# A change to a kernel

A Trainium2 kernel in raw Bass. Each change is traced through the code before it is run; then its result is given, and at the end why.

## The inputs

From the reference program:

~~~python
D_MODEL = 1024
BATCH = 1
SEQ = 256
DEPTH = 2
N_EVEN = (DEPTH + 1) // 2
N_ODD = DEPTH // 2
D_HYENA = D_MODEL // 2
HYENA_ORDER = 2
SHORT_CONV = 3
FILTER_EMB = 33
FILTER_ORDER = 64
DECAY_FAST_PCT = 0.3
DECAY_SLOW_PCT = 1.5
DECAY_TARGET = 1e-2
HEAD_DIM = 64
N_Q_HEADS = (D_MODEL - D_HYENA) // HEAD_DIM
N_KV_HEADS = 2
WINDOW = 128
BLOCK = 128
D_IN0 = (HYENA_ORDER + 1) * D_HYENA + (N_Q_HEADS + 2 * N_KV_HEADS) * HEAD_DIM
RWKV_HEAD = 64
RWKV_HEADS = D_MODEL // RWKV_HEAD
LORA_W = 64
LORA_A = 64
LORA_G = 160
GN_EPS = 64e-5
D_FF = 2816
NORM_EPS = 1e-6
kernel_name = 'hybrid_hyena_swa_rwkv7_macaron_encoder'
~~~

The reference program's inputs, by name, type and shape:

~~~text
x: float32 [1, 256, 1024]
ffn1_norm: float32 [2, 1024]
ffn1_wg: float32 [2, 1024, 2816]
ffn1_wu: float32 [2, 1024, 2816]
ffn1_wd: float32 [2, 2816, 1024]
mix_norm: float32 [2, 1024]
ffn2_norm: float32 [2, 1024]
ffn2_wg: float32 [2, 1024, 2816]
ffn2_wu: float32 [2, 1024, 2816]
ffn2_wd: float32 [2, 2816, 1024]
ab_w_in: float32 [1, 1024, 2304]
ab_conv_w: float32 [1, 3, 1536]
ab_conv_b: float32 [1, 1536]
hy_f1_w: float32 [1, 33, 64]
hy_f1_b: float32 [1, 64]
hy_f2_w: float32 [1, 64, 64]
hy_f2_b: float32 [1, 64]
hy_f3_w: float32 [1, 64, 64]
hy_f3_b: float32 [1, 64]
hy_f4_w: float32 [1, 64, 1024]
hy_sin_freq: float32 [1, 64]
hy_bias: float32 [1, 512]
attn_q_norm: float32 [1, 64]
attn_k_norm: float32 [1, 64]
attn_sink: float32 [1, 8]
ab_w_out: float32 [1, 1024, 1024]
rw_mu: float32 [1, 6, 1024]
rw_w_r: float32 [1, 1024, 1024]
rw_w_k: float32 [1, 1024, 1024]
rw_w_v: float32 [1, 1024, 1024]
rw_w_o: float32 [1, 1024, 1024]
rw_w0: float32 [1, 2, 1024]
rw_w1: float32 [1, 2, 1024, 64]
rw_w2: float32 [1, 2, 64, 1024]
rw_a0: float32 [1, 2, 1024]
rw_a1: float32 [1, 2, 1024, 64]
rw_a2: float32 [1, 2, 64, 1024]
rw_g1: float32 [1, 1024, 160]
rw_g2: float32 [1, 160, 1024]
rw_k_k: float32 [1, 1024]
rw_k_a: float32 [1, 1024]
rw_r_k: float32 [1, 16, 64]
rw_ln_w: float32 [1, 1024]
rw_ln_b: float32 [1, 1024]
~~~

## The kernel

This version passes the check below. Parts that the changes do not touch are left out, as marked.

~~~python
import math
from contextlib import ExitStack
import numpy as np
import concourse.bass as bass
from concourse import mybir
P = 128
C = 1024
L = 256
CT = C // P
F = 2816
FT = F // P
HT = 4
NQ, NKV, HD = 8, 2, 64
LORA_G = 160
CH = 64
NCH = L // CH
NU = 2 * NCH
BLK = CT * P
# ... lines 19 to 21 left out
IN_STEPS, OUT_STEPS, RKV_STEPS, LORA_STEPS, O_STEPS = 6, 3, 8, 2, 4
# ... lines 23 to 29 left out
S_LORA = S_RKV + RKV_STEPS
S_O = S_LORA + LORA_STEPS
S_FFN[3] = S_O + O_STEPS
STEPS = S_FFN[3] + FFN_STEPS
def blocks_in(s):
# ... lines 35 to 39 left out
    return {S_OUT + 2: 2, S_O + 3: 1}.get(s, 3)
# ... lines 41 to 49 left out
LEVELS = [2, 4, 8, 16, 32]
ARENA = 18390
_cn = [("ident", P), ("istack", CH), ("blockones", P), ("ones", P), ("sel", CT * 16), ("selt", CT * P), ("perm", P),
       ("first", 2 * CH), ("first_incl", 2 * P), ("strict_incl", 2 * P), ("level", len(LEVELS) * 2 * CH), ("reset", L)]
# ... lines 54 to 68 left out
def build(nc, io):
# ... lines 70 to 76 left out
    with ctx:
        def sb(name, shape, dt=fp32):
            return ctx.enter_context(nc.sbuf_tensor(name, shape, dt))
        def sem(name):
            return ctx.enter_context(nc.semaphore(name))
        X = sb("X", [P, CT, L])
        h_offset = nc.sbuf_base
        HH = sb("HH", [P, CT, L], f32r)
        HL = sb("HL", [P, CT, L], f32r)
        XSQ = sb("XSQ", [P, CT, L])
        raw = sb("raw", [P, 2, 3 * BLK])
# ... lines 88 to 93 stand in the diff
        prod, gs, us, sg = (work[:, n, :, :] for n in range(4))
        std = sb("std", [P, L])
        rstd = sb("rstd", [P, L])
# ... lines 97 to 102 stand in the diff
        ST = bank[2]
        DN = bank[4:8]
        def pcol(name, i=0):
            return par[:, COL[name] + i:COL[name] + i + 1]
# ... lines 107 to 112 left out
        blocks_done = sem("blocks_done")
# ... lines 114 to 127 left out
        def split_hi(act, s, width=3 * BLK, slot=None, uses=None):
            slot = s % 2 if slot is None else slot
            act.wait_ge(raw_full[slot], 16 * (s // 2 + 1) if uses is None else uses)
            act.wait_ge(blocks_done, 3 * s - 3) if not (isinstance(s, int) and s < 2) else None
# ... lines 132 to 143 left out
        def three(out_ap, lo_off, slot, xh, xl, start, stop, rows=slice(0, P), m=P, **kw):
# ... lines 145 to 156 left out
        def pe_down(pe, slot, b, par_, first, last=False):
            for m in range(CT):
                dst = DN[m // 2][:, (m % 2) * L:(m % 2) * L + L]
                w = b * BLK + m * P
                a, c_ = PH[:, par_, :], PL[:, par_, :]
                ins = three(dst, w, slot, a, c_, first and m % 2 == 0, last, skip_group_check=True)
                if last and m in (3, 5):
                    ins.then_inc(blocks_done, 1)
            ins.then_inc(blocks_done, 1)
        def pe_ffn(pe, n, s0, q0):
# ... lines 167 to 171 left out
            project(GU[0][:, 0:L], p0, 0, wait=wait_h).then_inc(blocks_done, 1)
            project(GU[0][:, L:2 * L], p0, 1).then_inc(blocks_done, 1)
            pe_stats(pe, n).then_inc(blocks_done, 1)
            def step(s, f, slot, first=False):
# ... lines 176 to 179 left out
                project(g[:, 0:L], slot, 0).then_inc(blocks_done, 1)
                project(g[:, L:2 * L], slot, 1).then_inc(blocks_done, 1)
                pe.wait_ge(pl_ready, q0 + f)
                pe_down(pe, slot, 2, (slot - p0 + 1) % 2, first)
            step(s0 + 1, 1, (p0 + 1) % 2, first=True)
# ... lines 185 to 245 left out
        def dve_ffn(dve, n, s0, q0):
# ... lines 247 to 249 left out
            def glue(f, o):
                dve.wait_ge(blocks_done, 3 * s0 + 3 * f + 2)
# ... lines 252 to 269 left out
        def dve_residual(dve, s, scale):
            for part, js in enumerate(((0, 1), (2,), (3,))):
                dve.wait_ge(blocks_done, 3 * s + part + 1)
# ... lines 273 to 281 left out
        at = [0]
# ... lines 283 to 290 left out
        UQ = place(6 * L).rearrange("p (m t) -> p m t", t=L)
# ... lines 292 to 295 left out
        at[0] = NHC + NFW + 4 * 512
        YRI = place(4 * 512).rearrange("p (i k c) -> p i k c", i=2, k=2)
        at[0] = NHC + NFW + 4 * 512
# ... lines 299 to 303 left out
        at[0] = after_u
# ... lines 305 to 331 left out
        dve_own = sem("dve_own")
# ... lines 333 to 445 left out
        def pe_mix0(pe):
            s0, n = S_IN, 1
            for m in range(18):
# ... lines 449 to 454 left out
                project(UB[m % 3][:, 0:L], s % 2, b, wait=wait).then_inc(blocks_done, 1)
# ... lines 456 to 469 left out
            for j in range(5):
                dst = (bank[3], GU[1], GU[0])[j // 2][:, (j % 2) * L:(j % 2) * L + L]
# ... lines 472 to 524 left out
        def pe_out(pe, s0):
            for m in range(CT):
# ... lines 527 to 529 left out
                dst = DN[m // 2][:, (m % 2) * L:(m % 2) * L + L]
                for k in range(CT):
                    if m == 0:
                        pe.wait_ge(mix_hl, (CT if s0 == S_O else 0) + k + 1)
                    last = three(dst, b * BLK + k * P, s % 2, HH[:, k, :], HL[:, k, :], k == 0, k == CT - 1)
                    if m == CT - 1 and k == 3:
                        last.then_inc(blocks_done, 1)
                last.then_inc(blocks_done, 1)
        def dve_out(dve, s0):
            for part, (js, done) in enumerate((((0, 1), 4), ((2,), 6), ((3,), 9))):
                dve.wait_ge(blocks_done, 3 * s0 + done)
# ... lines 541 to 587 left out
        def dve_mix0(dve, own):
            tt, stt = nc.vector.tensor_tensor, nc.vector.scalar_tensor_tensor
# ... lines 590 to 600 left out
            for m in range(18):
                if m % 3 == 0:
                    next_lo(dve, S_IN + m // 3 + 1)
                dve.wait_ge(blocks_done, 3 * S_IN + m + 1)
                dst = U3[:, m, 1:L + 1] if m < 12 else UQ[:, m - 12, :]
                tt(dst, UB[m % 3][:, 0:L], rstd[:, :], ALU.mult).then_inc(u_ready, 1)
                if 1 <= m <= 12:
                    conv(m - 1)
                if m == 12:
                    own.settle()
                    tt(UC[:, 8:12, :], UC[:, 8:12, :], UC[:, 4:8, :], ALU.mult).then_inc(z_ready, 1)
# ... lines 612 to 626 left out
            for c in range(HT):
# ... lines 628 to 635 left out
                tt(y, y, UC[:, c, :], ALU.mult).then_inc(ym_ready, 1)
# ... lines 637 to 640 left out
            for j in range(5):
# ... lines 642 to 645 left out
                else:
                    own(nc.vector.tensor_scalar(UQ[:, j, :], UQ[:, j, :], pcol("k_gain"), HD ** -0.5, ALU.mult, ALU.mult))
                    own.settle()
                    tt(KN[:, 0, :], UQ[:, j, :], src, ALU.mult).then_inc(qn_ready, 1)
            for h in range(NQ):
# ... lines 651 to 654 left out
                own(stt(out=SC[:, o, :, :], in0=dist[:, :, :], scalar=-SLOPES[h],
                        in1=DN[o][:, :].rearrange("p (a k) -> p a k", a=2), op0=ALU.mult, op1=ALU.add))
# ... lines 657 to 663 left out
                own(tt(aden, asum, aes, ALU.add))
# ... lines 665 to 677 left out
        at[0] = 0
        R, K, V = (place(CT * L) for _ in range(3))
        LW = place(2 * CT * L)
        XI4, XI5 = (LW[:, n * CT * L:(n + 1) * CT * L].rearrange("p (k t) -> p k t", t=L) for n in range(2))
        place(-(arena_offset // 4 + at[0]) % 8)
        ag_at = at[0]
        AG = place(2 * CT * L)
        mixparts = nc.alloc_sbuf_tensor_at("mixparts", [P, 2, CT, L], f32r, offset=arena_offset + 4 * ag_at)
        PARTS = [(HH, HL), (mixparts[:, 0], mixparts[:, 1])]
        h_at = at[0]
# ... lines 688 to 692 left out
        at[0] = h_at
# ... lines 694 to 696 left out
        fixed = [[scan2, 2 * CT * L, 0], [work[:, :, :, :].rearrange("p i o t -> p (i o t)"), 8 * L, 0],
                 [XSQ[:, :, :].rearrange("p k t -> p (k t)"), CT * L, 0], [arena, ARENA, at[0]]]
        odd = [[scan[:, (2 * n + 1) * 3 * BLK:(2 * n + 2) * 3 * BLK], 3 * BLK, 0] for n in range(2)]
        odd.append([raw[:, 1, :], 3 * BLK, 0])
        def splace(n, pools=None):
            for pool in pools or odd + fixed:
                if pool[2] + n <= pool[1]:
                    pool[2] += n
                    return pool[0][:, pool[2] - n:pool[2]]
            raise ValueError((n, [p[1] - p[2] for p in odd + fixed]))
        def per_unit(n=NU, w=CH, pools=None):
            return splace(n * w, pools).rearrange("p (u s) -> p u s", s=w)
        def pair(n=NU, w=CH):
            return [per_unit(n, w), per_unit(n, w, fixed)]
        CE = splace(2 * L, fixed)
        AR = [a.rearrange("p u (i t) -> p u i t", i=2) for a in pair(NU, 2 * CH)]
        BQ = pair(NU, 2 * CH)
        AQ, KTK, BTK = pair(), pair(), pair()
        VTK = pair(NCH)
        QF = per_unit(pools=fixed)
        RCH, UCH, SCH0, SCH1 = (per_unit(2, pools=fixed) for _ in range(4))
# ... lines 718 to 725 stand in the diff
        TMPK = splace(L)
        RB = TMPK
        etot = [small[:, 40:48], small[:, 48:56]]
        omk = small[:, 24:24 + CT]
        GH, GL = sb("GH", [P, 2, L], f32r), sb("GL", [P, 2, L], f32r)
        blockones, istack = ccols("blockones", P), ccols("istack", CH)
        def mask64(name, off):
            return ccols(name, CH, off).rearrange("p (o s) -> p o s", o=1).broadcast_to([P, NCH, CH])
        def mask(name, z):
            return ccols(name, P, z * P).rearrange("p (o s) -> p o s", o=1).broadcast_to([P, NCH, P])
        def by_unit(a):
            return a.rearrange("p (u t) -> p u t", t=CH)
# ... lines 738 to 748 left out
        ka_ready, c_ready, e_ready = sem("ka_ready"), sem("c_ready"), sem("e_ready")
        tm_ready, rb_ready, bo_done, bo_read = sem("tm_ready"), sem("rb_ready"), sem("bo_done"), sem("bo_read")
        kd_ready, al_ready, be_ready, vc_ready = sem("kd_ready"), sem("al_ready"), sem("be_ready"), sem("vc_ready")
# ... lines 752 to 757 stand in the diff
        gn_mean, gn_sq, gn_ss, gn_root, gn_rec, gn_bc, gn_af, gn_c = (sem(f"gn_{n}") for n in
                                                                      "mean sq ss root rec bc af c".split())
        g_done, gn_n = sem("g_done"), sem("gn_n")
# ... lines 761 to 763 left out
        def pe_mix1(pe):
# ... lines 765 to 767 left out
            for i in range(6):
                for m in range(OUTS[i]):
# ... lines 770 to 776 left out
                    project(UB[g % 3][:, 0:L], s % 2, b, inp=PARTS[i % 2], wait=wait).then_inc(blocks_done, 1)
# ... lines 778 to 782 left out
            for i in range(2):
                pe.wait_ge(lr_lo, i + 1)
                s, b = S_LORA + 1, 1 + i
                for m in range(CT):
                    for z in range(2):
# ... lines 788 to 791 left out
                        r = slice(64 * z, 64 * z + 64)
                        ins = three(UB[q % 3][:, 0:L], b * BLK + m * P, s % 2, PH[r, i, :], PL[r, i, :], True, True,
                                    rows=r)
                        if m == CT - 1 and z == 1:
                            ins.then_inc(blocks_done, 1)
# ... lines 797 to 822 left out
        def heads(dst, cols, w, x, start=True, stop=True):
            for h in range(2):
                r = slice(HD * h, HD * h + HD)
                last = nc.tensor.matmul(dst[r, cols], w[r], x[r], start=start, stop=stop)
# ... lines 827 to 832 stand in the diff
            pe.wait_ge(rb_ready, t + 1)
            nc.tensor.matmul(bank[7][:, 0:L], blockones, RB, start=True, stop=True).then_inc(bo_done, 1)
        def pe_tr(pe, t, p, n):
            if n:
# ... lines 837 to 841 left out
            for c in range(NCH if n == 0 else NU):
                last = heads(bank[7], at64(c), src[:, c], istack)
            last.then_inc(tr_done, 1)
        def pe_r(pe, t, p, i):
            for z, u in enumerate(units(i)):
                if i:
                    pe.wait_ge(s_ready, 6 * t + 2 * i)
                    pe.wait_ge(uu_ready, 4 * t + i)
                    heads(bank[4], at64(z), AR[p][:, u, 0], SCH[i % 2][:, z], stop=False)
                elif z == 0:
                    pe.wait_ge(tr_ready, 3 * t + 3)
                    pe.wait_ge(t_ready, 12 * t + 12)
                    pe.wait_ge(a_ready, 2 * t + 2)
                last = heads(bank[4], at64(z), BQ[p][:, u, 0:CH], VTK[p][:, u % NCH], start=i == 0)
# ... lines 856 to 861 stand in the diff
        def pe_s(pe, t, p, i):
            if i == NCH - 1:
                return
            pe.wait_ge(uu_ready, 4 * t + i + 1)
            for z, u in enumerate(units(i)):
                dst, cols = bank[4], at64(4 + z)
                if i:
                    heads(dst, cols, istack, SCH[i % 2][:, z], stop=False)
                heads(dst, cols, KTK[p][:, u], VTK[p][:, u % NCH], start=i == 0, stop=False)
                last = heads(dst, cols, BTK[p][:, u], UCH[:, z], start=False)
            last.then_inc(s_done, 1)
        def pe_y(pe, t, p, i):
# ... lines 874 to 876 left out
            for z, u in enumerate(units(i)):
                c = u % NCH
                heads(bank[6], at64(c), VTK[p][:, c], BQ[p][:, u, CH:P], start=i == 0 and z == 0, stop=False)
                if i:
                    heads(bank[6], at64(c), SCH[i % 2][:, z], AR[p][:, u, 1], start=False, stop=False)
                last = heads(bank[6], at64(c), UCH[:, z], AQ[p][:, u], start=False, stop=i == NCH - 1 and z == 1)
            last.then_inc(y_done, 1)
        ZBANK, DBANK, BQBANK = (bank[0], bank[3]), (bank[1], bank[2]), (bank[5], bank[7])
        def pe_tile(pe, t, p, chunks, ahead):
# ... lines 886 to 889 left out
            if not (isinstance(t, int) and t == 0):
                pe.wait_ge(t_ready, 12 * t)
            for z in range(2):
                for c in range(NCH):
                    u = z * NCH + c
                    last = heads(DBANK[z], at64(c, P), beta[:, u], both(p, u))
                last.then_inc(aq_done, 1)
            for z in range(2):
                for c in range(NCH):
                    u = z * NCH + c
                    last = heads(ZBANK[z], at64(c), AR[p][:, u, 0], beta[:, u])
# ... lines 901 to 905 left out
            for z in range(2):
                for c in range(NCH):
                    u = z * NCH + c
                    last = heads(BQBANK[z], at64(c, P), kappa[:, u], both(p, u))
                last.then_inc(bq_done, 1)
            for n in range(len(LEVELS)):
                step = chunks and n < NCH
                if step:
                    pe_r(pe, t - 1, q, n)
                for z in range(2):
# ... lines 916 to 922 stand in the diff
                if step:
                    pe_u(pe, t - 1, n)
# ... lines 925 to 934 stand in the diff
                            pe_tr(pe, t, p, 0)
                        if step:
                            pe_s(pe, t - 1, q, n)
                        if n == 3:
                            if step:
# ... lines 940 to 942 left out
                if step and n < 3:
                    pe_y(pe, t - 1, q, n)
        def tile_of(a, j, z=0, n=1):
            return a[:, bass.ds(z * CT * L + j * L, L)]
        def act_operands(act, t, part):
            A, cp = nc.scalar.activation, ACT.Copy
            if part == 0:
                if not (isinstance(t, int) and t == 0):
                    act.wait_ge(al_ready, 2 * t)
                for z in range(2):
                    last = A(KAT[:, z * L:(z + 1) * L], tile_of(AG, t, z), ACT.Identity,
                             bias=small[:, bass.ds(24 + t, 1)], scale=par[:, bass.ds(COL["k_a"] + t, 1)])
                last.then_inc(ka_ready, 1)
            elif part == 1:
                if not (isinstance(t, int) and t == 0):
                    act.wait_ge(tr_done, 3 * t - 2)
                A(VC[:, :, :], tile_of(V, t).rearrange("p (c s) -> p c s", c=NCH), cp).then_inc(vc_ready, 1)
# ... lines 960 to 962 left out
                A(E1[:, :], CE[:, :], ACT.Exp, scale=-DECAY).then_inc(e_ready, 1)
                A(E3[:, :], CI[:, :], ACT.Exp, scale=DECAY).then_inc(e_ready, 1)
            elif part == 2:
                act.wait_ge(kd_ready, t + 1)
                A(E2[:, :], CI[:, :], ACT.Exp, scale=-DECAY).then_inc(e_ready, 1)
        def act_etot(act, t, p):
            A = nc.scalar.activation
            ci = CI[:, :].rearrange("p (z c t) -> p z c t", z=2, c=NCH)
            for z in range(2):
                last = A(etot[p][:, z * NCH:(z + 1) * NCH], ci[:, z, :, (CH - 1) if z == 0 else 0], ACT.Exp, scale=-DECAY)
            last.then_inc(e_ready, 1)
        def act_tr(act, t, p, n):
            act.wait_ge(tr_done, 3 * t + n + 1)
            dst = (VTK, KTK, BTK)[n][p]
            src = bank[7][:, 0:(NCH if n == 0 else NU) * CH].rearrange("p (c s) -> p c s", s=CH)
            nc.scalar.activation(dst[:, :, :], src, ACT.Copy).then_inc(tr_ready, 1)
        def act_s(act, t, p, i):
# ... lines 980 to 982 left out
            for z, u in enumerate(units(i)):
                nc.scalar.activation(SCH[(i + 1) % 2][:, z, :], bank[4][:, at64(4 + z)], ACT.Copy, scale=etot[p][:, u:u + 1])\
                    .then_inc(s_ready, 1)
        def act_tile(act, t, p, chunks, ahead):
            A, cp, q = nc.scalar.activation, ACT.Copy, 1 - p
            for z in range(2):
                act.wait_ge(a_done, 2 * t + z + 1)
                A(ABD[:, z], z_bank(z), cp).then_inc(abd_ready, 1)
            if ahead:
                act_operands(act, t + 1, 0)
            if chunks:
                act.wait_ge(e_ready, 4 * t)
            for n in range(len(LEVELS)):
# ... lines 996 to 1002 stand in the diff
                    act_s(act, t - 1, q, n)
                if ahead and n in (1, 2):
# ... lines 1005 to 1010 stand in the diff
            tt, z2 = nc.vector.tensor_tensor, slice(L, 2 * L)
            if not (isinstance(t, int) and t == 0):
                dve.wait_ge(e_ready, 4 * t)
                dve.wait_ge(al_ready, 2 * t)
            for z in range(2):
                own(nc.vector.tensor_tensor_scan(out=(CI if z == 0 else CE)[:, z * L:(z + 1) * L], data0=ccols("reset", L),
                                                 data1=tile_of(LW, t, z), initial=0.0, op0=ALU.mult, op1=ALU.add))
            own.settle()
            own(tt(CE[:, 0:L], CI[:, 0:L], tile_of(LW, t, 0), ALU.subtract))
            p1 = CE[:, z2].rearrange("p (c t) -> p c t", c=NCH)
            own(nc.vector.tensor_copy(small[:, 32:36], p1[:, :, CH - 1]))
            own.settle()
            own(tt(p1, small[:, 32:36].rearrange("p (c o) -> p c o", o=1).broadcast_to([P, NCH, CH]), p1, ALU.subtract))
            own.settle()
            tt(CI[:, z2], CE[:, z2], tile_of(LW, t, 1), ALU.add).then_inc(c_ready, 1)
        def dve_kb(dve, own, t, p):
            tt = nc.vector.tensor_tensor
# ... lines 1028 to 1030 left out
            for z in range(2):
                own(tt(BB[p][:, z * L:(z + 1) * L], tile_of(AG, t, z), tile_of(KK, t), ALU.mult))
                ins = tt(KD[p][:, z * L:(z + 1) * L], KAT[:, z * L:(z + 1) * L], tile_of(K, t), ALU.mult)
# ... lines 1034 to 1036 left out
        def dve_rb(dve, t):
            dve.wait_ge(tm_ready, t + 1)
            nc.vector.scalar_tensor_tensor(out=RB, in0=tile_of(R, t), scalar=par[:, bass.ds(COL["r_k"] + t, 1)], in1=TMPK,
# ... lines 1040 to 1060 left out
        def dve_uc(dve, t, i):
            dve.wait_ge(uu_done, 4 * t + i + 1)
            nc.vector.tensor_copy(UCH[:, :, :], bank[4][:, P:2 * P].rearrange("p (z v) -> p z v", z=2)).then_inc(uu_ready, 1)
        def dve_yt(dve, t):
# ... lines 1065 to 1070 stand in the diff
            def units_of(b):
                return b[:, :].rearrange("p (c s) -> p c s", c=NCH)
# ... lines 1073 to 1078 stand in the diff
                own(tt(TQ[:, z, 0], ABD[:, z], mask64("first", z * CH), ALU.mult))
                own.settle()
                tq = TQ[:, z].rearrange("p i c s -> p (i c) s")
                tt(tq, tq, eye, ALU.add).then_inc(t_ready, 1)
            if chunks:
                dve_rc(dve, t - 1, 0)
            for z in range(2):
                dve.wait_ge(bq_done, 2 * t + z + 1)
                tt(BQ[p][:, z * NCH:(z + 1) * NCH, :], units_of(BQBANK[z]), mask("strict_incl", z), ALU.mult).then_inc(a_ready, 1)
            for n in range(len(LEVELS)):
                step = chunks and n < NCH
                if step and n:
                    dve_rc(dve, t - 1, n)
                for z in range(2):
                    if z == 0 and step:
# ... lines 1094 to 1105 stand in the diff
                    dve_kb(dve, own, t + 1, q)
                if n == 3:
                    if chunks:
                        dve_yt(dve, t - 1)
                    if ahead:
                        dve_alpha(dve, t + 1, q)
                    dve_bonus(dve, t)
                if ahead and n == 4:
                    dve_rb(dve, t + 1)
        def pool_mixes(pool):
            pool.wait_ge(hx_ready, 1)
            for n in range(2):
# ... lines 1118 to 1120 left out
                for k in range(CT):
                    pool.wait_ge(pool_own, n * CT + k + 1)
                    nc.gpsimd.tensor_tensor(XI[4 + n][:, k, :], XI[4 + n][:, k, :], H[:, k, 1:L + 1], ALU.add)\
                        .then_inc(xp_ready, 1)
        def pool_last(pool):
            pool.wait_ge(hi_ready, S_O + 2)
            pool.wait_ge(lo_ready, S_O + 1)
            slot = (S_O + 1) % 2
            nc.gpsimd.tensor_tensor(WL[:, slot, :], raw[:, slot, :], WH[:, slot, :].bitcast(fp32), ALU.subtract)\
                .then_inc(lo_ready, 1)
        def pool_operands(pool, t, p, part):
            g = nc.gpsimd.tensor_tensor
            if part == 0:
                pool.wait_ge(kd_ready, t + 1)
                pool.wait_ge(e_ready, 4 * t + 2)
                g(BB[p], BB[p], E3, ALU.mult).then_inc(be_ready, 1)
            else:
                if not (isinstance(t, int) and t == 0):
                    pool.wait_ge(bo_done, t)
                g(TMPK, KD[p][:, 0:L], KD[p][:, L:2 * L], ALU.add).then_inc(tm_ready, 1)
                pool.wait_ge(tm_ready, t + 1)
                g(KD[p], KD[p], E3, ALU.mult).then_inc(be_ready, 1)
        def pool_tile(pool, t, p, ahead):
            for n in range(len(LEVELS)):
                for z in range(2):
                    if n == 0:
# ... lines 1147 to 1156 stand in the diff
            act_root(act, 4, (st_ready, 2))
            def hi(i, k):
                if i < 4:
                    act.wait_ge(xi_ready, CT * i + k + 1)
                else:
                    act.wait_ge(xp_ready, CT * (i - 4) + k + 1)
                if i >= 2 and k == 0:
                    act.wait_ge(blocks_done, 3 * s0 + FIRST[i - 2] + OUTS[i - 2])
                A(PARTS[i % 2][0][:, k, :], XI[i][:, k, :], ACT.Copy).then_inc(mx_hh, 1)
            for k in range(CT):
                hi(0, k)
            for i in range(6):
                for m in range(OUTS[i]):
                    g = FIRST[i] + m
                    if g % 3 == 0 and s0 + g // 3 + 1 < S_O:
                        next_hi(act, s0 + g // 3 + 1)
                    act.wait_ge(blocks_done, 3 * s0 + g + 1)
                    src = UB[g % 3][:, 0:L]
                    if i < 3:
                        A((R, K, V)[i][:, m * L:(m + 1) * L], src, ACT.Copy).then_inc(rkv_ready, 1)
                        hi(i + 1, m)
                    elif i == 3:
                        A(HID[:, 0, :], src, ACT.Tanh).then_inc(rkv_ready, 1)
                        act.wait_ge(rkv_ready, g + 1)
                        A(PH[:, 0, :], HID[:, 0, :], ACT.Copy).then_inc(lr_hi, 1)
                    elif i == 4:
                        A(HID[:, 1, :], src, ACT.Copy).then_inc(rkv_ready, 1)
                        act.wait_ge(rkv_ready, g + 1)
                        A(PH[:, 1, :], HID[:, 1, :], ACT.Copy).then_inc(lr_hi, 1)
                    else:
                        act.wait_ge(lr_lo, m + 1)
                        A(HID[:, m, :], src, ACT.Sigmoid).then_inc(rkv_ready, 1)
                        act.wait_ge(rkv_ready, g + 1)
                        A(GH[:, m, :], HID[:, m, :], ACT.Copy).then_inc(lr_hi, 1)
# ... lines 1191 to 1193 left out
                if i == 3:
                    act.wait_ge(mx_hl, 4 * CT)
                    for j in range(CT):
                        A(KSQ[:, j, :], K[:, j * L:(j + 1) * L], ACT.Square, scale=pcol("k_k", j)).then_inc(kk_sq, 1)
                if i == 4:
                    act.wait_ge(kk_max, 1)
                    A(RN[:, 0, :], KSQ[0:16, 0, :], ACT.Sqrt).then_inc(kk_root, 1)
            act.wait_ge(mx_hl, 6 * CT)
            q = 0
            for i, dst in enumerate((LW, AG)):
                for m in range(CT):
                    for z in range(2):
                        if m == CT - 1 and z == 1:
                            act.wait_ge(blocks_done, 3 * (S_LORA + 1) + 2 + i)
                        else:
                            act.wait_ge(lr_done, q + 1 - i)
                        A(dst[:, (z * CT + m) * L:(z * CT + m + 1) * L], UB[q % 3][:, 0:L], ACT.Sigmoid,
# ... lines 1211 to 1213 left out
            for part in range(3):
                act_operands(act, 0, part)
            act_etot(act, 0, 0)
            def act_step(t, p, c, a):
                act_tile(act, t, p, c, a)
                if not c:
                    next_hi(act, S_O)
# ... lines 1221 to 1226 left out
            next_hi(act, S_O + 1)
            act_groupnorm(act)
        def dve_mix1(dve, own):
            V_ = nc.vector
            tt, ts, stt = V_.tensor_tensor, V_.tensor_scalar, V_.scalar_tensor_tensor
# ... lines 1232 to 1244 left out
            def mix(i):
                if i:
                    dve.wait_ge(mx_hl, CT * i)
                for k in range(CT):
                    stt(out=XI[i][:, k, :], in0=XX[:, k, :], scalar=pcol("mu", MIXES[i] * CT + k), in1=H[:, k, 1:L + 1],
                        op0=ALU.mult, op1=ALU.add).then_inc(xi_ready, 1)
# ... lines 1251 to 1258 left out
            for i in range(6):
                for m in range(OUTS[i]):
# ... lines 1261 to 1263 left out
                    if i >= 3:
                        dve.wait_ge(lr_hi, g - 23)
                        hi, lo_, o = (PH, PL, i - 3) if i < 5 else (GH, GL, m)
                        tt(lo_[:, o, :], HID[:, o, :], hi[:, o, :].bitcast(fp32), ALU.subtract).then_inc(lr_lo, 1)
# ... lines 1268 to 1289 left out
            dve.wait_ge(blocks_done, 3 * S_O)
# ... lines 1291 to 1330 left out
        def dve_center(dve, js):
            for j in js:
                dve.wait_ge(gn_mean, min(2 * (j // 2) + 2, CT - 1) if j < CT - 1 else CT)
                nc.vector.scalar_tensor_tensor(out=ytile(j), in0=mean_bank(j), scalar=-1.0 / HD, in1=ytile(j),
                                               op0=ALU.mult, op1=ALU.add).then_inc(gn_c, 1)
        def pe_gate(pe, js):
            for j in js:
                pe.wait_ge(gn_c, min(2 * (j // 2) + 2, CT - 1))
                for i in range(2):
                    last = three(half_bank(MB, j), i * BLK + j * P, S_O % 2, GH[:, i, :], GL[:, i, :], i == 0, i == 1)
                    if j == CT - 1:
                        last.then_inc(blocks_done, 1)
                if j < CT - 1:
                    last.then_inc(g_done, 1)
        def pe_groupnorm(pe):
            pe.wait_ge(lo_ready, S_O + 1)
# ... lines 1347 to 1358 left out
            pe.wait_ge(lo_ready, S_O + 2)
            pe.wait_ge(gn_root, 1)
            for k in range(CT):
# ... lines 1362 to 1364 left out
                for m in range(2):
                    g = m + 2
                    last = three(half_bank(OB, m), g % 3 * BLK + k * P, (S_O + g // 3) % 2, HH[:, k, :], HL[:, k, :],
                                 k == 0 and m == 0, k == CT - 1, skip_group_check=True)
                    if k == CT - 1:
                        last.then_inc(blocks_done, 1)
            for m in range(2, CT):
                g = m + 2
                s, b = S_O + g // 3, g % 3
# ... lines 1374 to 1377 left out
                for k in range(CT):
                    last = three(half_bank(OB, m), b * BLK + k * P, s % 2, HH[:, k, :], HL[:, k, :], k == 0, k == CT - 1)
                    if m == CT - 1 and k in (2, 5):
                        last.then_inc(blocks_done, 1)
                last.then_inc(blocks_done, 1)
        def act_groupnorm(act):
            A = nc.scalar.activation
            act.wait_ge(bo_read, CT)
            for j in range(CT):
                A(K[:, j * L:(j + 1) * L], K[:, j * L:(j + 1) * L], ACT.Identity, bias=pcol("ln_b", j)).then_inc(gn_af, 1)
            act_squares_y(act, (CT - 1,))
            act.wait_ge(gn_ss, 1)
            A(RN[:, 0, :], bank[7][0:16, 0:L], ACT.Sqrt, bias=eps6[0:16, 1:2], scale=1.0 / HD).then_inc(gn_root, 1)
            for j in range(CT):
                act_mixed(act, j, CT)
            for s in (2, 3, 4):
                next_hi(act, S_O + s)
        def dve_groupnorm(dve, own):
            tt, stt = nc.vector.tensor_tensor, nc.vector.scalar_tensor_tensor
            def gated(js):
                for j in js:
                    if j < CT - 2:
                        dve.wait_ge(g_done, 2 * (j // 2) + 2)
                    else:
                        dve.wait_ge(blocks_done, 3 * S_O + 2)
# ... lines 1403 to 1405 left out
                    own(tt(k, k, half_bank(MB, j), ALU.mult))
# ... lines 1407 to 1413 left out
            for j in range(CT + 1):
                if j in (1, 2, 3):
                    gated((j + 4,))
                if j < CT:
                    own.settle()
                    dve.wait_ge(gn_bc, j + 1)
                    tt(ytile(j), ytile(j), bank[4 + j % 2][:, 0:L], ALU.mult).then_inc(gn_n, 1)
# ... lines 1421 to 1423 left out
                    tt(ymix[:, j % 2, :], ytile(j), K[:, j * L:(j + 1) * L], ALU.add).then_inc(ym_ready, 1)
                if j:
                    dve_mixed(dve, j - 1, CT)
            for s in (2, 3, 4):
                next_lo(dve, S_O + s)
            for part, (js, done) in enumerate((((0, 1), 6), ((2,), 8), ((3,), 12))):
                dve.wait_ge(blocks_done, 3 * S_O + done)
                for j in js:
                    last = tt(X[:, 2 * j:2 * j + 2, :], OB[j][:, :].rearrange("p (a n) -> p a n", a=2),
                              X[:, 2 * j:2 * j + 2, :], ALU.add)
                last.then_inc(x_ready, 1)
        @block.sync
        def _(sp):
            for dst, src in ((hcst, hconst_d), (fw, fw_d), (par[:, :], par_d), (cst[:, :], const_d), (X[:, :, :], xT)):
                sp.dma_start(dst, src).then_inc(loaded, 16)
            for s in range(2):
                sp.dma_start(raw[:, s, :], stream[s]).then_inc(raw_full[s], 16)
            def load(s, u):
                sp.dma_start(raw[:, u, :], stream[s]).then_inc(raw_full[u], 16)
# ... lines 1443 to 1448 stand in the diff
                with sp.Fori(0, n) as i:
                    for u in range(2):
                        sp.wait_ge(lo_ready, 2 * i + (first - 1 + u))
                        load(2 * i + (first + u), (first + u) % 2)
                for s in range(first + 2 * n, end):
                    sp.wait_ge(lo_ready, s - 1)
                    load(s, s % 2)
            sp.wait_ge(x_ready, 3 * len(NORM_TILES))
            sp.dma_start(out, X[:, :, :]).then_inc(stored, 16)
            sp.wait_ge(stored, 16)
        @block.tensor
        def _(pe):
# ... lines 1461 to 1469 left out
        def _(act):
# ... lines 1471 to 1485 left out
            act_mix1(act)
            act_norm_in(act, 5, ("ffn2_norm", CT))
            act_ffn(act, 5, S_FFN[3], 3 * FT)
        @block.gpsimd
# ... lines 1490 to 1495 stand in the diff
            pool_last(pool)
        @block.vector
        def _(dve):
            own = Own(dve, dve_own)
# ... lines 1500 to 1522 left out
def _consts():
# ... lines 1524 to 1528 left out
    put("istack", np.tile(np.eye(CH), (2, 1)))
    put("blockones", (r[:, None] // HD == r[None, :] // HD) * 1.0)
    put("ones", np.ones((P, P)))
    for j in range(CT):
        put("sel", (np.arange(16)[None, :] == 2 * j + r[:, None] // HD) * 1.0, 16 * j)
        put("selt", (r[:, None] == 2 * j + r[None, :] // HD) * 1.0, P * j)
    put("perm", (r[:, None] == (r[None, :] + HD) % P) * 1.0)
    t, s = np.arange(CH)[:, None], np.arange(CH)[None, :]
    for z in range(2):
        pair = (t // 2 == s // 2) & ((t > s) if z == 0 else (t < s))
        before = (s < t) if z == 0 else (s > t)
        incl = np.tile((before | (s == t)).T * 1.0, (2, 1))
        put("first", np.tile(pair * 1.0, (2, 1)), z * CH)
        put("first_incl", np.concatenate([np.tile(pair.T * 1.0, (2, 1)), incl], 1), z * P)
        put("strict_incl", np.concatenate([np.tile(before.T * 1.0, (2, 1)), incl], 1), z * P)
        for n, b in enumerate(LEVELS):
            m = (t // (2 * b) == s // (2 * b)) & ((t // b > s // b) if z == 0 else (t // b < s // b))
            put("level", np.tile(m * 1.0, (2, 1)), (z * len(LEVELS) + n) * CH)
    put("reset", np.tile((np.arange(L) % CH != 0) * 1.0, (P, 1)))
    return c
def _hconsts():
# ... lines 1550 to 1559 left out
    tt = (t.astype(f32) / f32(L - 1)).astype(f32)
    deltas = np.abs(np.linspace(math.log(1e-2) / 1.5, math.log(1e-2) / 0.3, 512).astype(f32))
    put("window", np.exp((-tt[:, None] * deltas[None, :]).astype(np.float64)))
# ... lines 1563 to 1567 left out
    feat = np.concatenate([tt[:, None], np.cos(ang), -np.sin(ang)], axis=1)
    c[:FILTER_EMB, HC["feat"]:HC["feat"] + L] = feat.T
    return c
def _blocks(i):
# ... lines 1572 to 1576 left out
    for n, (name, layer) in enumerate((("ffn1", 0), ("ffn2", 0), ("ffn1", 1), ("ffn2", 1))):
        g, u, d = (i[f"{name}_{k}"][layer] for k in ("wg", "wu", "wd"))
# ... lines 1579 to 1628 left out
def kernel(**inputs):
# ... lines 1630 to 1633 left out
    io = [nc.dram_tensor(n, a.shape, mybir.dt.float32, kind="ExternalInput").ap() for n, a in arrays.items()]
    io.append(nc.dram_tensor("out", (P, CT, L), mybir.dt.float32, kind="ExternalOutput").ap())
# ... lines 1636 to 1639 left out
~~~

## The check

Each version is built for the chip and then run in the instruction-level simulator with its race detector on. The run must end, and the outputs must be finite and agree with the reference within bounds. A version can fail by a data race, a semaphore race, a deadlock, NaN or inf, wrong values, a read of memory that it has not written, or a refusal by the build. The simulator fills memory that was never written with NaN and refuses most reads of bytes that still belong to an earlier tile. The race detector takes semaphore waits and drains, with what follows from them, as order. Queue order serves between TensorE's matmuls and transposes, except in the row-tile case below; on another engine it does not order a compute instruction's write after an earlier compute instruction's read, whatever the distance. It also counts as data races, when nothing orders them, two engines on one PSUM bank and 32-partition quadrant, reads included; two matmuls from different row tiles of one tiling mode into one bank and quadrant; and two Pool instructions in which different Q7 cores both read or both write the same 16 partitions, the cores being counted from each operand's start partition. A wait on an engine's compute instruction covers its earlier compute instructions. Most reads of SBUF or PSUM bytes last written under another tensor's name are refused, padding included.

## Change 1, to the kernel above

~~~diff
--- before.py
+++ after.py
@@ -88,6 +88,7 @@
         w_offset = nc.sbuf_base
         WH = sb("WH", [P, 2, 3 * BLK], f32r)
         WL = sb("WL", [P, 2, 3 * BLK], f32r)
+        p_offset = nc.sbuf_base
         PH = sb("PH", [P, 2, L], f32r)
         PL = sb("PL", [P, 2, L], f32r)
         work = sb("work", [P, 4, 2, L])
@@ -97,6 +98,7 @@
         par = sb("par", [P, NPAR])
         cst = sb("cst", [P, NCONST])
         scan = nc.alloc_sbuf_tensor_at("scan", [P, 4 * 3 * BLK], fp32, offset=w_offset)
+        scan3 = nc.alloc_sbuf_tensor_at("scan3", [P, 4 * L], fp32, offset=p_offset)
         scan2 = nc.alloc_sbuf_tensor_at("scan2", [P, 2 * CT * L], fp32, offset=h_offset)
         bank = [ctx.enter_context(nc.psum_tensor(f"bank{i}", [P, 512], fp32)) for i in range(8)]
         GU = bank[0:2]
@@ -718,8 +720,11 @@
         SCH = (SCH0, SCH1)
         BB, KD = ([splace(2 * L), splace(2 * L)] for _ in range(2))
         TQ = splace(2 * NU * CH).rearrange("p (z i c s) -> p z i c s", z=2, i=2, c=NCH)
-        ABD, ZB = (splace(NU * CH).rearrange("p (z c s) -> p z c s", z=2, c=NCH) for _ in range(2))
+        ABD = splace(NU * CH).rearrange("p (z c s) -> p z c s", z=2, c=NCH)
+        zpools = [[scan3, 4 * L, 0]] + odd + fixed
         XL = [splace(NU * CH).rearrange("p (z c s) -> p z c s", z=2, c=NCH) for _ in LEVELS]
+        ZB = [splace(NU * CH, zpools).rearrange("p (z c s) -> p z c s", z=2, c=NCH) for _ in LEVELS[:-1]]
+        ZB.append(splace(NU * CH // 2, zpools).rearrange("p (z c s) -> p z c s", z=2, c=NCH))
         VC = per_unit(NCH)
         E2, E3 = (splace(2 * L) for _ in range(2))
         E1, KAT = CE, E2
@@ -752,6 +757,7 @@
         tr_done, tr_ready, a_done, a_ready = sem("tr_done"), sem("tr_ready"), sem("a_done"), sem("a_ready")
         aq_done, bq_done, abd_ready = sem("aq_done"), sem("bq_done"), sem("abd_ready")
         xl_ready, z_done, zb_ready, d_done, t_ready = (sem(n) for n in "xl_ready z_done zb_ready d_done t_ready".split())
+        zb_clear, qf_ready = sem("zb_clear"), sem("qf_ready")
         r_done, r_ready, uu_done, uu_ready, y_done, s_done, s_ready = (
             sem(n) for n in "r_done r_ready uu_done uu_ready y_done s_done s_ready".split())
         yt_ready = sem("yt_ready")
@@ -827,6 +833,17 @@
             return last
         def both(p, u):
             return AR[p][:, u].rearrange("p i t -> p (i t)")
+        def side(a, n, h):
+            b = LEVELS[n]
+            return a.rearrange("p (k h b) -> p k h b", h=2, b=b)[:, :, h, :]
+        def late(z):
+            return 1 - z
+        def side_heads(dst, at, n, w, x):
+            for h in range(2):
+                r = slice(HD * h, HD * h + HD)
+                out_ = dst[r, at:at + CH // 2].rearrange("p (k b) -> p k b", b=LEVELS[n])
+                last = nc.tensor.matmul(out_, w[r], x[r], start=True, stop=True)
+            return last
         def at64(n, w=CH):
             return slice(n * w, (n + 1) * w)
         def pe_bonus(pe, t):
@@ -856,6 +873,8 @@
             last.then_inc(r_done, 1)
         def pe_u(pe, t, i):
             pe.wait_ge(r_ready, 4 * t + i + 1)
+            if i == 0:
+                pe.wait_ge(qf_ready, 2 * t + 2)
             for z, u in enumerate(units(i)):
                 last = heads(bank[4], at64(2 + z), QF[:, u], RCH[:, z])
             last.then_inc(uu_done, 1)
@@ -916,7 +935,7 @@
                     pe.wait_ge(xl_ready, 10 * t + 2 * n + z + 1)
                     pe.wait_ge(t_ready, 12 * t + 2 * n + z + 1)
                     for c in range(NCH):
-                        last = heads(ZBANK[z], at64(c), XL[n][:, z, c], TQ[:, z, 1, c])
+                        last = side_heads(ZBANK[z], c * CH // 2, n, XL[n][:, z, c], side(TQ[:, z, 1, c], n, late(z)))
                     last.then_inc(z_done, 1)
                 if n in (1, 2):
                     pe_tr(pe, t, p, n)
@@ -925,10 +944,13 @@
                 for z in range(2):
                     pe.wait_ge(zb_ready, 10 * t + 2 * n + z + 1)
                     for c in range(NCH):
-                        last = heads(DBANK[z], at64(NCH + c), TQ[:, z, 0, c], ZB[:, z, c])
+                        zb = ZB[n][:, z, c]
+                        zb = side(zb, n, late(z)) if n < len(LEVELS) - 1 else zb.rearrange("p (k b) -> p k b", k=1)
+                        last = side_heads(DBANK[z], P + c * CH // 2, n, TQ[:, z, 0, c], zb)
                     if n < len(LEVELS) - 1:
                         for c in range(NCH):
-                            last = heads(DBANK[z], at64(c), ZB[:, z, c], TQ[:, z, 0, c])
+                            last = side_heads(DBANK[z], c * CH // 2, n, ZB[n][:, z, c],
+                                              side(TQ[:, z, 0, c], n, 1 - late(z)))
                     last.then_inc(d_done, 1)
                     if z == 0:
                         if n == 0:
@@ -996,7 +1018,14 @@
                 step = chunks and n < NCH
                 for z in range(2):
                     act.wait_ge(z_done, 10 * t + 2 * n + z + 1)
-                    A(ZB[:, z], z_bank(z), cp).then_inc(zb_ready, 1)
+                    if n == 0 and t == 0 and z == 0:
+                        act.wait_ge(zb_clear, 1)
+                    zb = ZB[n][:, z].rearrange("p c s -> p (c s)")
+                    if n < len(LEVELS) - 1:
+                        zb = side(zb, n, late(z))
+                    else:
+                        zb = zb.rearrange("p (k b) -> p k b", b=LEVELS[n])
+                    A(zb, ZBANK[z][:, 0:P].rearrange("p (k b) -> p k b", b=LEVELS[n]), cp).then_inc(zb_ready, 1)
                 if n < 3:
                     act_tr(act, t, p, n)
                 if step:
@@ -1005,6 +1034,11 @@
                     act_operands(act, t + 1, n)
                 if ahead and n == 3:
                     act_etot(act, t + 1, q)
+            for z in range(2):
+                act.wait_ge(t_ready, 12 * t + 10 + z - 1)
+                keep = side(TQ[:, z, 1].rearrange("p c s -> p (c s)"), len(LEVELS) - 1, 1 - late(z))
+                A(side(QF[:, z * NCH:(z + 1) * NCH, :].rearrange("p c s -> p (c s)"), len(LEVELS) - 1, 1 - late(z)), keep, cp)\
+                    .then_inc(qf_ready, 1)
         def z_bank(z):
             return ZBANK[z][:, 0:NCH * CH].rearrange("p (c s) -> p c s", s=CH)
         def dve_prefix(dve, own, t):
@@ -1065,6 +1099,10 @@
             dve.wait_ge(y_done, 4 * t + 4)
             dve.wait_ge(rb_ready, t + 1)
             nc.vector.tensor_scalar(tile_of(R, t), bank[6][:, 0:L], 1.0, None, ALU.mult).then_inc(yt_ready, 1)
+        def both_sides(a, b, h):
+            w = NCH * CH
+            first, step = (0, w + b) if h else (b, w - b)
+            return bass.AP(a.tensor, a.offset + first, [[a.ap[0][0], P], [step, 2], [2 * b, w // (2 * b)], [1, b]])
         def dve_tile(dve, t, p, chunks, ahead, own):
             tt, q = nc.vector.tensor_tensor, 1 - p
             eye = istack.rearrange("p (o s) -> p o s", o=1).broadcast_to([P, 2 * NCH, CH])
@@ -1073,6 +1111,8 @@
             for z in range(2):
                 dve.wait_ge(aq_done, 2 * t + z + 1)
                 aq = units_of(DBANK[z])
+                if t:
+                    dve.wait_ge(qf_ready, 2 * t + z - 1)
                 own(tt(TQ[:, z, 1], aq[:, :, 0:CH], mask64("first_incl", z * P), ALU.mult))
                 own(tt(AQ[p][:, z * NCH:(z + 1) * NCH, :], aq[:, :, CH:P], mask64("first_incl", z * P + CH), ALU.mult))
                 dve.wait_ge(abd_ready, 2 * t + z + 1)
@@ -1094,12 +1134,14 @@
                         dve_uc(dve, t - 1, n)
                     dve.wait_ge(d_done, 10 * t + 2 * n + z + 1)
                     dve.wait_ge(t_ready, 12 * t + 2 * n + z + 1)
+                    b = LEVELS[n]
                     if n < len(LEVELS) - 1:
-                        tq = TQ[:, z].rearrange("p i c s -> p (i c s)")
-                        tt(tq, tq, DBANK[z][:, :], ALU.add).then_inc(t_ready, 1)
+                        tq = both_sides(TQ[:, z], b, late(z))
+                        tt(tq, tq, DBANK[z][:, 0:L].rearrange("p (i k b) -> p i k b", i=2, b=b), ALU.add).then_inc(t_ready, 1)
                     else:
-                        tt(QF[:, z * NCH:(z + 1) * NCH, :], TQ[:, z, 1],
-                           DBANK[z][:, L:2 * L].rearrange("p (c s) -> p c s", s=CH), ALU.add).then_inc(t_ready, 1)
+                        tt(side(QF[:, z * NCH:(z + 1) * NCH, :].rearrange("p u s -> p (u s)"), n, late(z)),
+                           side(TQ[:, z, 1].rearrange("p c s -> p (c s)"), n, late(z)),
+                           DBANK[z][:, P:L].rearrange("p (k b) -> p k b", b=b), ALU.add).then_inc(t_ready, 1)
                 if ahead and n == 0:
                     dve_prefix(dve, own, t + 1)
                 if ahead and n == 1:
@@ -1147,10 +1189,9 @@
                         pool.wait_ge(abd_ready, 2 * t + z + 1)
                     nc.gpsimd.tensor_tensor(XL[n][:, z], ABD[:, z], mask64("level", (z * len(LEVELS) + n) * CH), ALU.mult)\
                         .then_inc(xl_ready, 1)
-                if ahead and n == 2:
-                    pool_operands(pool, t + 1, 1 - p, 0)
-                if ahead and n == 3:
-                    pool_operands(pool, t + 1, 1 - p, 1)
+            if ahead:
+                for part in range(2):
+                    pool_operands(pool, t + 1, 1 - p, part)
         def act_mix1(act):
             s0 = S_RKV
             A = nc.scalar.activation
@@ -1443,6 +1484,7 @@
             for first, end in ((2, S_O + 1), (S_O + 1, STEPS)):
                 if first == S_O + 1:
                     sp.wait_ge(t_ready, 12 * CT)
+                    sp.wait_ge(qf_ready, 2 * CT)
                 n = (end - first) // 2
                 if n <= 0:
                     continue
@@ -1490,6 +1532,10 @@
         def _(pool):
             pool_mixes(pool)
             pool.wait_ge(kk_ready, 1)
+            pool.wait_ge(blocks_done, 3 * S_O)
+            for zb in ZB[:-1]:
+                last = nc.gpsimd.memset(zb, 0.0)
+            last.then_inc(zb_clear, 1)
             for part in range(2):
                 pool_operands(pool, 0, 0, part)
             tiles(lambda t, p, c, a: pool_tile(pool, t, p, a))
~~~

### Trace

**Step 1, the hunks in order.**
- `p_offset`, `scan3`: a [P, 1024] fp32 alias over PH and PL.
- `ZB`: becomes five per-level buffers; `zpools` puts `scan3` first.
- `zb_clear`, `qf_ready`: new semaphores.
- `side`, `late`, `side_heads`: half-column matmuls.
- `pe_u`: waits `qf_ready` at i == 0.
- `pe_tile`: Z and D products write 32 columns per chunk into ZBANK and DBANK.
- `act_tile`: strided copies into `ZB[n]`, one `zb_clear` wait, two closing copies from TQ to QF.
- `both_sides`: hand-built AP for the DVE update of half of each TQ plane; QF gets only its late side from DVE.
- `dve_tile`: waits `qf_ready` before rewriting TQ.
- `pool_tile`: both operand parts move behind the level loop.
- SP waits `qf_ready`; Pool waits `blocks_done` and clears four ZBs.

**Step 2, the alias.** PH is 2·256·4 = 2048 bytes and PL the same. `scan3` is 4·256·4 = 4096 bytes from PH's start, so it ends where PL ends. Are PH or PL still wanted when Pool clears? Their last mix1 readers are the LORA matmuls; the last of these, i=1, m=7, z=1, carries the last increment of step S_LORA+1 = S_O-1. `pool.wait_ge(blocks_done, 3 * S_O)` covers it. The gate uses GH and GL instead. Reads of ZB0 and ZB1 go through the `scan3` name, as do their memsets and ACT writes, so the name rule is met.

**Step 3, placement.** The odd pools hold 3072 floats each. odd0 takes AR, BQ, AQ, KTK (1024+1024+512+512, full). odd1 takes BTK 512, VTK 256, BB 1024, KD 1024 = 2816. odd2 takes TQ 1024, ABD 512, XL0-2 1536 = 3072. `scan2` fills at 4096 with CE and the second copies. `work` has 1280 after VTK, QF and the four small ones, and 1792 after XL3. XL4 goes to XSQ. ZB0 and ZB1 fill `scan3`; ZB2 and ZB3 take XSQ to 1536; ZB4 (256) closes odd1. VC closes `work`, E2 closes XSQ, E3 and TMPK (768 floats) go to the arena. R, K, V, LW, AG take 14336 of 18390 plus small padding; lines 694 to 696 are left out, so the total cannot be formed. Demand on these pools grew by 1792-1024 = 768 floats. Nothing printed shows an overflow.

**Step 4, the clears.** Memsets write XSQ and `scan3`. Can ACT overtake them? For t=0, n=0, z=0 ACT waits `zb_clear` 1, on the fourth memset, which covers the earlier three. PE reads the zero columns only after `zb_ready`, incremented behind that wait. Later tiles write only the same late sides, so the zeros persist. All memsets start at partition 0, so Q7 cores keep their own partitions. Other mix1 users of XSQ are in left-out lines; the kept `kk_ready` wait and the new `blocks_done` wait both precede the clears.

**Step 5, algebra at z=0.** XL has rows t late, columns s early. Z = XL.T @ TQ1 has nonzero columns only at late t, and `late(0)` = 1 picks the second half. D second = TQ0.T @ ZB needs the late columns, stored at P + 32c. D first = ZB.T @ TQ0 has nonzero columns at early s, `1 - late(z)`, stored at 32c; ZB as the stationary operand has all 64 columns, zeros included. At z=1 the mask is t//b < s//b, so late is side 0 and the TQ0 columns are side 1: mirrored correctly. The products left out are exact zeros.

**Step 6, shapes.** n=0, b=2: rhs and output are [64, 16, 2]; ACT copies [128, 64, 2] from ZBANK columns 0:128. n=2, b=8: rhs [64, 4, 8], ACT [128, 16, 8]. n=4, b=32: ZB4 per z is 4×32 and its per-chunk view is [64, 1, 32]; ACT copies [128, 4, 32]. Every column read was written by both head halves.

**Step 7, `both_sides`.** w=256. For h=1, starts are 0 and 256+b. For h=0, starts are b and w = 256. Counts at b=2 are [2],[64],[2], against DBANK 0:256 split i=2, k=64, b=2. Plane 0 receives D first and plane 1 D second. The partition step is the tensor's own row, as the Trainium skill's page on SBUF demands of dim 0, and later steps stay inside the row. One PSUM input and one SBUF input are legal for VectorE.

**Step 8, QF.** Per tile `t_ready` rises by 2+10. Level 3 gives 12t+9 and 12t+10; ACT waits exactly these, so the early TQ1 side is final. Level 4 writes no TQ. Does ACT overwrite QF while PE's `pe_u(t-1, 3)` reads it? ACT first waited `z_done` 10t+9 and 10t+10, and those matmuls follow `pe_u` at n=3 on PE. DVE's late half waits `d_done` of n=4, also later. The halves are disjoint bytes. PE reading QF of tile t-1 waits `qf_ready` 2(t-1)+2 = 2t, and `t_ready` 12t.

**Step 9, TQ reuse.** At t=1: z=0 waits 1, z=1 waits 2, matching the copies of tile 0. At t=7: 13 and 14. SP's reload of raw slot 1, which holds TQ, waits 16. No count exceeds what ACT gives.

**Step 10, symbolic t.** `t == 0` and `if t:` lack the `isinstance` guard used elsewhere; `tiles` is left out. A symbolic t that compares unequal and is truthy gives the desired waits, and an extra `zb_clear` 1 wait would be harmless.

**Step 11, Pool order.** The operands for t+1 now follow XL4 of tile t. XL needs only `abd_ready`. `kd_ready` t+2 comes from `dve_kb` at n=1, `e_ready` 4t+6 from ACT at n=1, `bo_done` t+1 from PE's bonus in tile t. DVE needs `tm_ready` t+2 only after level 4. No cycle appears. ACT's next E3 write, in tile t+1 at n=1, follows a `z_done` that needs this tile's XL, issued on Pool after those E3 reads; that chain orders it.

**Step 12, weighing.** No fault was found. The riskiest access is PE reading cleared halves of ZB in PH/PL and XSQ, closed by `pool.wait_ge(blocks_done, 3 * S_O)` and `act.wait_ge(zb_clear, 1)`. Remaining doubt lies in arena space and the symbolic tests. The forecast is a pass.

Verdict before the run: it passes the check (chance of passing: 80 in 100).

### Result

The version passed the check. It also gave the right result on a Trainium2 chip.

## Why change 1 passed

A near version failed with a data race:

~~~text
RaceCondition: Single-core race (core 0)
WRITE(raw) without proper synchronization with prior op READ(raw) which is Activation instruction #522, but this WRITE is only synchronized with Activation instructions through #521.
Prior Instruction I-8402 : ACT Activation wait:S[t_ready]>=21 out=[dt.float32@work_set+256:[[2048, 128], [64, 4], [1, 32]]] in=[dt.float32@raw_set+3328:[[6144, 128], [64, 4], [1, 32]], 0, 1, 0] func=ActivationFunctionType.Copy  update:S[qf_ready]++1
[cut]
~~~

From that version to this one:

~~~diff
--- before.py
+++ after.py
@@ -1112,4 +1112,6 @@
                 dve.wait_ge(aq_done, 2 * t + z + 1)
                 aq = units_of(DBANK[z])
+                if t:
+                    dve.wait_ge(qf_ready, 2 * t + z - 1)
                 own(tt(TQ[:, z, 1], aq[:, :, 0:CH], mask64("first_incl", z * P), ALU.mult))
                 own(tt(AQ[p][:, z * NCH:(z + 1) * NCH, :], aq[:, :, CH:P], mask64("first_incl", z * P + CH), ALU.mult))
@@ -1483,4 +1485,5 @@
                 if first == S_O + 1:
                     sp.wait_ge(t_ready, 12 * CT)
+                    sp.wait_ge(qf_ready, 2 * CT)
                 n = (end - first) // 2
                 if n <= 0:
~~~

The easiest place to break is TQ. Each tile now ends with ACT copying the settled half of `TQ[:, z, 1]` into QF. DVE rewrites that plane at the start of the next tile, before its `abd_ready` wait, and `aq_done` comes from PE matmuls that do not depend on the copy. The line `dve.wait_ge(qf_ready, 2 * t + z - 1)` orders it: two copies per tile make 2t-1 and 2t exactly the previous tile's counts. SP reuses the same bytes, since TQ lies in raw slot 1, and waits `2 * CT` = 16.

The near version lacks both waits. Its prior instruction waits `t_ready` 21 = 12·1+10+0-1, so it is tile 1's z=0 copy. It reads raw+3328, which is slot 1's start 3072 plus the 256 of plane 0, and writes work+256, the start of QF. The racing write was ordered with ACT only through #521, one instruction short of the copy. That writer is cut from the message; it is likely DVE's first TQ write of tile 2. The SP hunk guards the later stream reload; its absence alone was not run.

The deciding rule, a write needs a wait covering an earlier read on another engine, comes from the check and the message. The original kernel had no ACT copy out of TQ to protect.

The trace in hindsight. The forecast was right. Step 9 decided it: waits 1 and 2 at t=1, 13 and 14 at t=7, and 16 on SP match two copies per tile. Recomputed, the pool placement (2816, 3072, 4096 and 2048 floats), the 768-float growth and the `t_ready` values 12t+9 and 12t+10 also hold. Step 12 named the cleared ZB halves as the riskiest access rather than TQ, though step 9 had closed TQ. Step 3 left the arena total open because of left-out lines, step 4 left other XSQ users, and step 10 assumed how a symbolic `t` compares; the pass settles the space and shows no fault from the other two.

To carry over. When a change adds a copy on another engine out of a buffer that is reused each tile and also aliases a streaming slot, check that every next writer, compute and DMA alike, is ordered after that copy, as here by a wait on the copy's own semaphore with the previous tile's count.
